# A change to a kernel

A Trainium2 kernel in raw Bass. Each change is traced through the code before it is run; then its result is given, and at the end why.

## The inputs

From the reference program:

~~~python
D_MODEL = 1024
BATCH = 1
SEQ = 512
DEPTH = 1
HEAD_DIM = 64
ATT_Q_HEADS = 8
ATT_KV_HEADS = 2
ATT_GROUP = ATT_Q_HEADS // ATT_KV_HEADS
WINDOW = 128
ROPE_THETA = 10000.0
SGU_HEADS = 8
SGU_CHUNK = 128
ATT_WIDTH = ATT_Q_HEADS * HEAD_DIM
KV_WIDTH = ATT_KV_HEADS * HEAD_DIM
SGU_WIDTH = SGU_HEADS * HEAD_DIM
MIX_WIDTH = ATT_WIDTH + SGU_WIDTH
IN_COLS = ATT_WIDTH + 2 * KV_WIDTH + 2 * SGU_WIDTH
SPLITS = (ATT_WIDTH, ATT_WIDTH + KV_WIDTH, ATT_WIDTH + 2 * KV_WIDTH,
          ATT_WIDTH + 2 * KV_WIDTH + SGU_WIDTH)
PEER_HEADS = 8
PEER_N_KEYS = 128
PEER_N_EXPERTS = PEER_N_KEYS * PEER_N_KEYS
PEER_TOPK = 16
PEER_QDIM = 256
PEER_TOKEN_BLOCK = 128
EPS = 1e-6
kernel_name = "hybrid_sgu_swa_sink_peer_block"
_drawn_inputs = setup_inputs
def setup_inputs(seed: int = 0) -> dict:
    key = jax.random.key(seed)
    ks = jax.random.split(key, 24)
    f32 = jnp.float32
    L, D = DEPTH, D_MODEL
    nrm = lambda k, shape, s: jax.random.normal(k, shape, f32) * s
    gain = lambda k, shape: 1.0 + 0.05 * jax.random.normal(k, shape, f32)
    return {
        "x": jax.random.normal(ks[0], (BATCH, SEQ, D), f32),
        "c": jax.random.normal(ks[1], (BATCH, D), f32),
        "w_ada": nrm(ks[2], (L, D, 6 * D), 0.5 * D ** -0.5),
        "b_ada": nrm(ks[3], (L, 6 * D), 0.02),
        "g_pre_mix": gain(ks[4], (L, D)),
        "g_post_mix": gain(ks[5], (L, D)),
        "g_pre_ffn": gain(ks[6], (L, D)),
        "g_post_ffn": gain(ks[7], (L, D)),
        "w_in": nrm(ks[8], (L, D, IN_COLS), D ** -0.5),
        "w_s": nrm(ks[9], (L, SGU_HEADS, SGU_CHUNK, SGU_CHUNK), SGU_CHUNK ** -0.5),
        "b_s": 1.0 + nrm(ks[10], (L, SGU_HEADS, SGU_CHUNK), 0.02),
        "sgu_ln_g": gain(ks[11], (L, SGU_HEADS, HEAD_DIM)),
        "sgu_ln_b": nrm(ks[12], (L, SGU_HEADS, HEAD_DIM), 0.02),
        "sinks": nrm(ks[13], (L, ATT_Q_HEADS), 0.5),
        "g_att_out": gain(ks[14], (L, ATT_WIDTH)),
        "g_sgu_out": gain(ks[15], (L, SGU_WIDTH)),
        "w_out": nrm(ks[16], (L, MIX_WIDTH, D), MIX_WIDTH ** -0.5),
        "w_query": nrm(ks[17], (L, D, PEER_HEADS * PEER_QDIM), D ** -0.5),
        "sub_keys": nrm(ks[18], (L, PEER_HEADS, 2, PEER_N_KEYS, PEER_QDIM // 2), (PEER_QDIM // 2) ** -0.5),
        "expert_down": nrm(ks[19], (L, PEER_N_EXPERTS, D), D ** -0.5),
        "expert_up": nrm(ks[20], (L, PEER_N_EXPERTS, D), PEER_HEADS ** -0.5),
    }
def setup_inputs(seed=0):
    import zlib
    import numpy as np
    out = dict(_drawn_inputs(seed))
    spreads = {}
    factors = {'g_post_ffn': 4.131, 'b_s': 3.058, 'sgu_ln_b': 3.895, 'sinks': 7.413}
    for name, (base, spread) in spreads.items():
        noise = np.random.default_rng([zlib.crc32(name.encode()), seed]).standard_normal(out[name].shape)
        drawn = base * np.exp(spread * noise) if base else spread * noise
        out[name] = __import__('jax').numpy.asarray(drawn.astype(out[name].dtype))
    for name, factor in factors.items():
        out[name] = (out[name] * factor).astype(out[name].dtype)
    return out
~~~

## The kernel

This version passes the check below. Parts that the changes do not touch are left out, as marked.

~~~python
from contextlib import ExitStack
import numpy as np
import concourse.bass as bass
from concourse import mybir
from concourse.alu_op_type import AluOpType as ALU
F32 = mybir.dt.float32
BF16 = mybir.dt.bfloat16
U32 = mybir.dt.uint32
ACT = mybir.ActivationFunctionType
AX_X = mybir.AxisListType.X
P = 128
D, SEQ = 1024, 512
NB = SEQ // P
KD = D // P
HD = 64
QH, KVH = 8, 2
GROUP = QH // KVH
SGU_H = 8
ATT_W, KV_W, SGU_W = QH * HD, KVH * HD, SGU_H * HD
IN_COLS = ATT_W + 2 * KV_W + 2 * SGU_W
TK_IN_W = {NB - 2: (0, 1), NB - 1: (4, 5)}
PROJ = [(0, ATT_W), (ATT_W, 2 * KV_W), (ATT_W + 2 * KV_W, SGU_W), (ATT_W + 2 * KV_W + SGU_W, SGU_W)]
PH, TOPK, NKEY = 8, 16, 128
HP = PH * 2
DENSE_B = 2
DT = DENSE_B * P
GATHER_B = NB - DENSE_B
UNITS = GATHER_B * PH
TILES = NKEY
TILES_UNIT = TILES // UNITS
HALF_T = TILES // GATHER_B
BATCH = 8
BATCHES = DT // BATCH
TRING = 4
EPS = 1e-6
MASKED = -1e30
REMOVED = -3e38
RING = 4
PARTS = TOPK // RING
WRING = 6
ADA_CHUNKS = 6 * KD
# ... lines 42 to 72 left out
def bank_turns(names):
    return {name: (n % 2, n // 2) for n, name in enumerate(names)}
def matmul_uses():
    out = []
    for stage, b in steps():
        if stage in ("ADA_COL", "ADA_ROW"):
            out += [("ada", b, half) for half in range(2)]
        elif stage == "P":
            out += [("proj", b, c) for c in range(len(PROJ))]
        elif stage == "W":
            out += [("y", b, half) for half in range(2)]
        elif stage == "Q":
            out += [("query", 4 * b + j) for j in range(4)] + [("score", b, tb) for tb in range(2)]
    return bank_turns(out)
# ... lines 87 to 116 left out
def hybrid_block(nc, x, cols, rows, w_ada, w_in, w_s, b_s, sinks, w_out, w_query, keys, down, up,
                 down_tiles, cos_tab, sin_tab, masks, ident_in, iota_in, out):
    MM, TR = matmul_uses(), transpose_uses()
    x1_dram = nc.dram_tensor("x1_kept", (NB, P, D), F32, kind="Internal").ap()
    with ExitStack() as ctx:
        def sb(name, shape, dt=F32):
            return ctx.enter_context(nc.sbuf_tensor(name, shape, dt))
        def psum(name, shape):
            return ctx.enter_context(nc.psum_tensor(name, shape, F32))
        def sem(name):
            return ctx.enter_context(nc.semaphore(name))
        W = sb("W", [P, KD * IN_COLS + KD * D])
# ... lines 129 to 131 left out
        def from_w(n):
            w_at[0] += n
            return W[:, w_at[0] - n:w_at[0]]
# ... lines 135 to 139 left out
        chosen = from_w(2 * DT)
        gates_d = from_w(DT)
        index = from_w(UNITS * TOPK).bitcast(U32)
        gates = from_w(UNITS * TOPK)
        assert w_at[0] <= 2816
        keys_sb = W[:, 2816:2816 + HP * P].rearrange("p (h n) -> p h n", h=HP)
        qhT = W[:, 4864:4864 + 2 * 4 * 2 * P].rearrange("p (r h n) -> p r h n", r=2, h=4)
        scores_d = W[:, 6912:6912 + DENSE_B * HP * P]
        hot_j = W[:, 2816:2816 + 2 * BATCH * P].rearrange("p (r t j) -> p r t j", r=2, t=BATCH)
        hot_i = W[:, 4864:4864 + 2 * BATCH * HALF_T].rearrange("p (r t i) -> p r t i", r=2, t=BATCH)
        x1_dense = W[:, 2816:2816 + DENSE_B * D].rearrange("p (b n) -> p b n", b=DENSE_B)
        gate_mat = W[:, 6144:6144 + DT * HALF_T].rearrange("p (t i) -> p t i", t=DT)
        wring = sb("wring", [P, WRING, KD, P])
        x_sb = sb("x_sb", [P, NB, D])
        h2T = sb("h2T", [P, 2, KD, 2 * P])
# ... lines 155 to 162 left out
        WORK = 15488
        work = sb("work", [P, WORK])
        at = [0]
        def take(n):
            at[0] += n
            assert at[0] <= WORK, at[0]
            return work[:, at[0] - n:at[0]]
# ... lines 170 to 214 left out
        iota = sb("iota", [P, P])
# ... lines 216 to 230 left out
        tr = psum("tr", [P, 2, 512])
# ... lines 232 to 299 left out
        best_d_ready = sem("best_d_ready")
        gate_exp_d = sem("gate_exp_d")
        chosen_ready = sem("chosen_ready")
        hot_ready = sem("hot_ready")
        gate_full = sem("gate_full")
        gate_stored = sem("gate_stored")
        act_full = sem("act_full")
        tile_gelu = sem("tile_gelu")
        weights_ready = sem("weights_ready")
        tile_done = sem("tile_done")
# ... lines 310 to 333 left out
        act_chain = sem("act_chain")
        pool_chain = sem("pool_chain")
        def linker(eng, chain):
            n = [0]
            def link(ins):
                n[0] += 1
                ins.then_inc(chain, 1)
                eng.wait_ge(chain, n[0])
            return link
        N_CONSTS = 13
        block = ctx.enter_context(nc.Block())
        @block.sync
        def _(sp):
            USED = chunk_signals(MM)
            def chunk_free(n):
                bank, turn = USED[n]
                if bank is None:
                    sp.wait_ge(chunk_used, turn)
                else:
                    sp.wait_ge(mm_full[bank], turn + 1)
            def chunk(n, source):
                if n >= WRING:
                    chunk_free(n - WRING)
                sp.dma_start(wring[:, n % WRING], source).then_inc(chunk_in[n % WRING], 16)
# ... lines 358 to 363 left out
            sp.dma_start(mask_sb, masks[:, P:3 * P]).then_inc(consts_in, 16)
            sp.dma_start(iota[:], iota_in).then_inc(consts_in, 16)
            sp.dma_start(bs_sb[:], b_s).then_inc(consts_in, 16)
            sp.dma_start(sink_sb[:], sinks.partition_broadcast(P)).then_inc(consts_in, 16)
# ... lines 368 to 404 left out
            with sp.Fori(0, TILES // TRING, 1) as i:
                for r in range(TRING):
# ... lines 407 to 409 left out
                                 ).then_inc(tile_down_in[r], 16)
                    sp.wait_ge(tile_done, n + 1)
                    sp.dma_start(tile_up[r], up[bass.ds(n * P, P), :]).then_inc(tile_up_in[r], 16)
            sp.wait_ge(gate_full, 2 + GATHER_B * BATCHES)
            for b in range(DENSE_B):
                sp.dma_start(x1_dense[:, b], x1_dram[b]).then_inc(x1_dense_in, 16)
            sp.wait_ge(dense_out, DENSE_B)
# ... lines 417 to 420 left out
        def _(pool):
            link = linker(pool, pool_chain)
            link(nc.gpsimd.memset(halves[:], -0.5))
            def rsqrt(ready, done, n, at_, width=1):
                pool.wait_ge(ready, n)
                nc.gpsimd.tensor_tensor(at_, at_, halves[:, 0:1].to_broadcast([P, width]),
                                        ALU.pow).then_inc(done, 1)
# ... lines 428 to 440 left out
            pool.wait_ge(mixer_dve, 1)
            def gather(table, ring, free, arrived, r, side, first):
                pool.wait_ge(free, first + r + 1)
                pool.sem_inc(issue_ok, 1)
                nc.gpsimd.indirect_dma_start(
                    ring[:, r % RING], None, table,
                    bass.IndirectOffsetOnAxis(ap=staged[:, side, r:r + 1], axis=0),
                ).then_inc(arrived[r % RING], 16)
# ... lines 449 to 463 left out
        def _(act):
# ... lines 465 to 467 left out
            def scale_shift(key, out_of, gain_of, shift_of, done):
                bank, turn = TR[key]
                act.wait_ge(tr_full[bank], turn + 1)
                for j in range(4):
                    k = 4 * key[-1] + j
                    shift = shift_of(k) if shift_of else 0.0
                    last = nc.scalar.activation(out_of(k), tr[:, bank, j * P:(j + 1) * P],
                                                ACT.Identity if shift_of else ACT.Copy,
                                                bias=shift, scale=gain_of(k))
                link(last)
                act.sem_inc(tr_free[bank], 1)
                act.sem_inc(done, 1)
# ... lines 480 to 498 left out
            for stage, b in steps():
                if stage == "N":
                    act.wait_ge(x_in, 16 * (b + 1))
                    if b:
                        bank, turn = TR["x", b - 1, 1]
                        act.wait_ge(tr_full[bank], turn + 1)
                        act.wait_ge(x_ms, b)
                    nc.scalar.activation(junk, x_sb[:, b], ACT.Square, accum_out=st[:, 1:2]).then_inc(x_squared, 1)
                    act.wait_ge(x_rs, b + 1)
                    nc.scalar.activation(xn, x_sb[:, b], ACT.Copy, scale=st[:, 0:1]).then_inc(xn_ready, 1)
                elif stage == "T":
                    act.wait_ge(mod_ready, 2)
# ... lines 511 to 551 left out
                elif stage == "O":
# ... lines 553 to 566 left out
                    nc.scalar.activation(yn[:, 512:1024], u_sb[:, b % 2], ACT.Copy,
                                         scale=st[:, 3:4]).then_inc(mix_ready, 1)
                elif stage == "F1":
                    act.wait_ge(x1_ready, b + 1)
                    nc.scalar.activation(junk, x_sb[:, b], ACT.Square, accum_out=st[:, 9:10]).then_inc(x1_squared, 1)
                    act.wait_ge(x1_rs, b + 1)
                    nc.scalar.activation(xn2, x_sb[:, b], ACT.Copy, scale=st[:, 8:9]).then_inc(xn2_ready, 1)
                elif stage == "F2":
                    act.wait_ge(mod_ready, 4)
# ... lines 576 to 583 left out
            def h2_rows(b):
                for part in range(2):
                    bank, turn = TR["h2", b, part]
                    act.wait_ge(tr_full[bank], turn + 1)
                    link(nc.scalar.activation(h2[:, b % 2, part * 512:(part + 1) * 512], tr[:, bank, :], ACT.Copy))
                    act.sem_inc(tr_free[bank], 1)
                act.sem_inc(h2_ready, 1)
# ... lines 591 to 595 left out
            def gate_softmax(unit):
                act.wait_ge(best_ready, unit + 1)
                nc.scalar.activation(gate_e[:], best_v[:], ACT.Exp, bias=gate_s[:, 0:1],
                                     accum_out=gate_s[:, 1:2]).then_inc(gate_exp, 1)
            def store_gates(half):
                if half:
                    act.wait_ge(weights_ready, half * HALF_T)
                with act.Fori(0, BATCHES // 2, 1) as i:
                    for side in range(2):
                        n = i * 2 + (side + half * BATCHES)
                        act.wait_ge(gate_full, n + 3)
                        nc.scalar.activation(
                            gate_mat[:, bass.ds(i * (2 * BATCH) + side * BATCH, BATCH)],
                            tr[:, side].rearrange("p (t i) -> p t i", t=BATCH), ACT.Copy).then_inc(gate_stored, 1)
            def tile_activations(unit, t):
                act.wait_ge(act_full, unit * TILES_UNIT + t + 1 + TRING)
                act.wait_ge(tile_done, unit * TILES_UNIT + t + 1)
                nc.scalar.activation(weights[:, t % TRING], mm[:, t % 2, 0:DT], ACT.Gelu).then_inc(tile_gelu, 1)
            def experts(unit, more):
                for part in range(PARTS):
                    tile_activations(unit, 2 * part)
                    act.wait_ge(down_free, unit * TOPK + (part + 2) * RING)
                    nc.scalar.activation(gelus[:, part], dots[:, part], ACT.Gelu).then_inc(gelu_ready, 1)
                    tile_activations(unit, 2 * part + 1)
                if more:
                    gate_softmax(unit + 1)
            gate_softmax(0)
            for b in range(GATHER_B):
                store_gates(b)
                with act.Fori(0, PH - 1, 1) as h:
                    experts(h + b * PH, True)
                experts(b * PH + PH - 1, b < GATHER_B - 1)
                act.wait_ge(y2_ready, b + 1)
                link(nc.scalar.activation(square_junk, acc[:, 0],
                                          ACT.Square, accum_out=fin[:, 0:1]))
                nc.scalar.activation(fin[:, 1:2], fin[:, 0:1], ACT.Sqrt, bias=eps_sb[:],
                                     scale=1.0 / D).then_inc(y2_rms, 1)
                act.wait_ge(out_ready, b + 1)
                act.dma_start(out[(DENSE_B + b) * P:(DENSE_B + b + 1) * P, :], acc[:, 1]).then_inc(out_done, 16)
                if b < GATHER_B - 1:
                    act.wait_ge(out_done, 16 * (b + 1))
                    act.dma_start(acc[:, 1], x1_dram[DENSE_B + b + 1]).then_inc(x1_back, 16)
            act.wait_ge(tile_done, TRING + TILES)
            for b in range(DENSE_B):
                for half in range(2):
# ... lines 641 to 644 left out
            nc.scalar.activation(soft_d[:, 0, 6:8], soft_d[:, 0, 4:6], ACT.Sqrt, bias=eps_sb[:],
                                 scale=1.0 / D).then_inc(dense_rms, 1)
        @block.vector
        def _(dve):
            link = linker(dve, dve_chain)
            V = nc.vector
            link(V.memset(eps_sb[:], EPS))
            dve.wait_ge(consts_in, 16 * N_CONSTS)
            dve.wait_ge(c_ready, 1)
            V.tensor_copy(c_rows, c_act[:].unsqueeze(2).broadcast_to([P, KD, P])).then_inc(c_rows_ready, 1)
            link(V.tensor_tensor(wsT, wsT, causal.unsqueeze(1).broadcast_to([P, SGU_H, P]), ALU.mult))
            dve.sem_inc(wsT_ready, 1)
            def mean_square(squared, ready, n, source, target, width, count):
                dve.wait_ge(squared, n)
                V.tensor_scalar(target, source, 1.0 / count, EPS, ALU.mult, ALU.add).then_inc(ready, 1)
            def scale_shift(key, out_of, gain_of, shift_of, done):
                bank, turn = TR[key]
                dve.wait_ge(tr_full[bank], turn + 1)
                for j in range(4):
                    k = 4 * key[-1] + j
                    shift = shift_of(k) if shift_of else 0.0
                    last = V.tensor_scalar(out_of(k), tr[:, bank, j * P:(j + 1) * P], gain_of(k), shift,
                                           ALU.mult, ALU.add)
                link(last)
                dve.sem_inc(tr_free[bank], 1)
                dve.sem_inc(done, 1)
# ... lines 671 to 686 left out
            def ada_row(v, gain, factor):
                for half in range(2):
                    bank, turn = MM["ada", v, half]
                    cols_ = slice(half * 512, (half + 1) * 512)
                    dve.wait_ge(mm_full[bank], turn + 1)
                    link(V.tensor_tensor(gain[:, cols_], mm[:, bank, :], gain[:, cols_], ALU.add))
                    dve.sem_inc(mm_free[bank], 1)
                    link(V.tensor_tensor(gain[:, cols_], gain[:, cols_], factor[:, cols_], ALU.mult))
# ... lines 695 to 724 left out
            def top_sums(best, signal):
# ... lines 726 to 733 left out
                if signal:
                    dve.drain().then_inc(best_ready, 1)
                else:
                    dve.drain()
                V.max_index(best_j[:, 8:16], best[:, 8:16], cand)
                dve.drain()
            def chosen_keys(target):
                V.tensor_scalar(pos_u[:, 0], best_j[:], 4, None, ALU.logical_shift_right)
                V.tensor_scalar(pos_u[:, 1], best_j[:], TOPK - 1, None, ALU.bitwise_and)
                dve.drain()
                V.tensor_copy(pos_f[:], pos_u[:])
                dve.drain()
                V.tensor_tensor(onehot, iota[:, 0:TOPK].unsqueeze(1).broadcast_to([P, 2 * TOPK, TOPK]),
                                pos_f[:].rearrange("p a k -> p (a k)").unsqueeze(2).broadcast_to([P, 2 * TOPK, TOPK]),
                                ALU.is_equal)
                dve.drain()
                hot4 = onehot.rearrange("p (a k) j -> p a k j", a=2)
                V.tensor_tensor(hot4, hot4, top_f[:].unsqueeze(2).broadcast_to([P, 2, TOPK, TOPK]), ALU.mult)
                dve.drain()
                V.tensor_reduce(target, hot4, AX_X, ALU.add)
                dve.drain()
            def expert_numbers(unit):
                V.scalar_tensor_tensor(expert_f[:], sel[:, 0], float(NKEY), sel[:, 1], ALU.mult, ALU.add)
                dve.drain()
                V.tensor_copy(index[:, bass.ds(unit * TOPK, TOPK)], expert_f[:]).then_inc(index_ready, 1)
            def gate_values(unit):
                dve.wait_ge(gate_exp, unit + 1)
                V.reciprocal(gate_s[:, 2:3], gate_s[:, 1:2])
                dve.drain()
                V.tensor_scalar(gates[:, bass.ds(unit * TOPK, TOPK)], gate_e[:], gate_s[:, 2:3], None, ALU.mult)
                dve.drain()
            chosen4 = chosen.rearrange("p (a m) -> p a m", a=2)
            def top_dense(unit):
                dve.wait_ge(scores_ready, unit // 4 + 1)
                n = unit % DENSE_B * PH + unit // DENSE_B
                first = n * 2 * P
                top_keys([scores_d[:, first + p * P:first + (p + 1) * P] for p in range(2)])
                top_sums(best_d[:, n], False)
                chosen_keys(chosen4[:, :, n * TOPK:(n + 1) * TOPK])
            def dense_gates():
                u = DENSE_B * PH
                link(V.tensor_copy(soft_d[:, 0], best_d[:, :, 0]))
                V.tensor_tensor(best_d, best_d, soft_d[:, 0].unsqueeze(2).broadcast_to([P, u, TOPK]),
                                ALU.subtract).then_inc(best_d_ready, 1)
                dve.wait_ge(gate_exp_d, 1)
                link(V.tensor_reduce(soft_d[:, 0], best_d, AX_X, ALU.add))
                link(V.reciprocal(soft_d[:, 1], soft_d[:, 0]))
                V.tensor_tensor(gates_d.rearrange("p (u k) -> p u k", u=u), best_d,
                                soft_d[:, 1].unsqueeze(2).broadcast_to([P, u, TOPK]), ALU.mult
                                ).then_inc(chosen_ready, 1)
            for stage, b in steps():
# ... lines 785 to 908 left out
                if (stage, b) == ("F2", NB - 1):
                    dve.sem_inc(mixer_dve, 1)
                    dve.wait_ge(mixer_pe, 1)
                    dve.wait_ge(mixer_act, 1)
                    V.tensor_copy(c_rows2, c_act[:].unsqueeze(2).broadcast_to([P, KD, P])).then_inc(c_rows_ready, 1)
            def transposed_gates():
                for n, (target, width) in enumerate(((chosen, 4 * P), (gates_d, 2 * P))):
                    bank, turn = TR["onehot", n]
                    dve.wait_ge(tr_full[bank], turn + 1)
                    link(V.tensor_copy(target, tr[:, bank, 0:width]))
                    dve.sem_inc(tr_free[bank], 1)
            def one_hot_rows(half):
                with dve.Fori(0, BATCHES // 2, 1) as i:
                    for side in range(2):
                        n = i * 2 + (side + half * BATCHES)
                        t0 = i * (2 * BATCH) + side * BATCH
                        dve.wait_ge(gate_full, n + 1)
                        V.tensor_tensor(hot_i[:, side],
                                        iota[:, half * HALF_T:(half + 1) * HALF_T].unsqueeze(1)
                                        .broadcast_to([P, BATCH, HALF_T]),
                                        chosen[:, bass.ds(t0, BATCH)].unsqueeze(2).broadcast_to([P, BATCH, HALF_T]),
                                        ALU.is_equal)
                        for t in range(BATCH):
                            V.tensor_scalar(hot_j[:, side, t], iota[:], chosen[:, bass.ds(t0 + (DT + t), 1)],
                                            gates_d[:, bass.ds(t0 + t, 1)], ALU.is_equal, ALU.mult)
                        dve.drain().then_inc(hot_ready, 1)
            def dot_products(unit, b, part):
                for r in range(RING):
                    dve.wait_ge(down_in[r], unit * (16 * PARTS) + 16 * (part + 1))
                    dve.wait_ge(down_free, unit * TOPK + (part + 1) * RING + r - 1)
                    V.tensor_tensor_reduce(out=dot_junk[:, r % 2], in0=down_ring[:, r], in1=h2[:, b],
                                           scale=1.0, scalar=0.0, op0=ALU.mult, op1=ALU.add,
                                           accum_out=dots[:, part, r:r + 1]).then_inc(down_free, 1)
            def weighted_rows(unit, part):
                dve.wait_ge(gelu_ready, unit * PARTS + part + 1)
                V.tensor_tensor(coef[:, part], gelus[:, part],
                                gates[:, bass.ds(unit * TOPK + part * RING, RING)], ALU.mult)
                dve.drain()
                for r in range(RING):
                    dve.wait_ge(up_in[r], unit * (16 * PARTS) + 16 * (part + 1))
                    dve.wait_ge(up_free, unit * TOPK + (part + 1) * RING + r)
                    V.scalar_tensor_tensor(acc[:, 0], up_ring[:, r], coef[:, part, r:r + 1], acc[:, 0],
                                           ALU.mult, ALU.add).then_inc(up_free, 1)
            def tile_weights(unit, h, t):
                dve.wait_ge(tile_gelu, unit * TILES_UNIT + t + 1)
                V.tensor_tensor(weights[:, t % TRING], weights[:, t % TRING],
                                gate_mat[:, :, bass.ds(h * TILES_UNIT + t, 1)].rearrange("p t o -> p (t o)"),
                                ALU.mult).then_inc(weights_ready, 1)
            def experts(b, h, more):
                unit = h + b * PH
                for part in range(PARTS):
                    dot_products(unit, b, part)
                    tile_weights(unit, h, 2 * part)
                    if more and part == 0:
                        V.tensor_copy(key_s.rearrange("p a n -> p (a n)"),
                                      scores[:, bass.ds((unit + 1) * (2 * P), 2 * P)])
                        dve.drain()
                        top_keys([key_s[:, p] for p in range(2)])
                    if more and part == 1:
                        top_sums(best_v, True)
                    if more and part == 2:
                        chosen_keys(sel[:])
                        expert_numbers(unit + 1)
                    weighted_rows(unit, part)
                    tile_weights(unit, h, 2 * part + 1)
                if more:
                    gate_values(unit + 1)
            dve.sem_inc(down_free, RING)
# ... lines 977 to 982 left out
            gate_values(0)
            transposed_gates()
            link(V.memset(zeros, 0.0))
            for b in range(GATHER_B):
                one_hot_rows(b)
                link(V.memset(acc[:, 0], 0.0))
                dve.wait_ge(h2_ready, b + 1)
                dve.wait_ge(gate_stored, 2 + (b + 1) * BATCHES)
                with dve.Fori(0, PH - 1, 1) as h:
                    experts(b, h, True)
                experts(b, PH - 1, b < GATHER_B - 1)
                dve.drain().then_inc(y2_ready, 1)
                dve.wait_ge(y2_rms, b + 1)
                link(V.reciprocal(fin[:, 2:3], fin[:, 1:2]))
# ... lines 997 to 1014 left out
        def _(pe):
            T = nc.tensor
            chunks = [0]
            n_actT = [0]
            def fill(uses, free, key):
                bank, turn = uses[key]
                if turn:
                    pe.wait_ge(free[bank], turn)
                return bank
            def chunk():
                n = chunks[0]
                chunks[0] += 1
                pe.wait_ge(chunk_in[n % WRING], 16 * (n // WRING + 1))
                return wring[:, n % WRING]
            def transpose4(key, source):
                bank = fill(TR, tr_free, key)
                for j in range(4):
                    last = T.transpose(tr[:, bank, j * P:(j + 1) * P], source(j), ident[:])
                last.then_inc(tr_full[bank], 1)
            def actT_in():
                n_actT[0] += 1
                pe.wait_ge(actT_dve, n_actT[0])
                pe.wait_ge(actT_act, n_actT[0])
            def query(group):
                half, g = group // 4, group % 4
                if g == 0:
                    pe.wait_ge(h2T_dve, DENSE_B if half == 0 else NB)
                    pe.wait_ge(h2T_act, DENSE_B if half == 0 else NB)
                    pe.wait_ge(keys_in, 16)
                for j in range(4):
# ... lines 1045 to 1058 left out
            for stage, b in steps():
                if stage in ("ADA_COL", "ADA_ROW"):
                    pe.wait_ge(c_rows_ready, 2 if b == GT2 else 1)
                    left = c_rows2 if b == GT2 else c_rows
                    for half in range(2):
                        bank = fill(MM, mm_free, ("ada", b, half))
                        for m in range(4):
                            w = chunk()
                            for k in range(KD):
                                last = T.matmul(mm[:, bank, m * P:(m + 1) * P], left[:, k], w[:, k],
                                                start=(k == 0), stop=(k == KD - 1))
                            last.then_inc(chunk_used if m < 3 else mm_full[bank], 1)
                elif stage == "T":
                    pe.wait_ge(xn_ready, b + 1)
# ... lines 1073 to 1153 left out
                    bank, turn = TR["ffn", NB - 1, 1]
                    pe.wait_ge(tr_full[bank], turn + 1)
                    pe.sem_inc(mixer_pe, 1)
            def gate_matrix(half):
                with pe.Fori(0, BATCHES // 2, 1) as i:
                    for side in range(2):
                        n = i * 2 + (side + half * BATCHES)
                        pe.wait_ge(hot_ready, n + 1)
                        pe.wait_ge(gate_stored, n + 1)
                        for t in range(BATCH):
                            last = T.matmul(tr[:, side, t * HALF_T:(t + 1) * HALF_T], hot_j[:, side, t],
                                            hot_i[:, side, t], start=True, stop=True)
                        last.then_inc(gate_full, 1)
            def tile_products(slot, arrived, bank):
                pe.wait_ge(tile_down_in[slot], arrived)
                for k in range(KD):
                    last = T.matmul(mm[:, bank, 0:DT], tile_down[slot][:, k], h2T[:, 0, k],
                                    start=(k == 0), stop=(k == KD - 1))
                last.then_inc(act_full, 1)
            def tile_sums(unit, t):
                slot = t % TRING
                pe.wait_ge(weights_ready, unit * TILES_UNIT + t + 1)
                pe.wait_ge(tile_up_in[slot], unit * (16 * TILES_UNIT // TRING) + 16 * (t // TRING + 1))
                for b in range(DENSE_B):
                    for half in range(2):
                        last = T.matmul(y_bank[b][half], weights[:, slot, b * P:(b + 1) * P],
                                        tile_up[slot][:, half * 512:(half + 1) * 512], start=False, stop=False,
                                        skip_group_check=True)
                last.then_inc(tile_done, 1)
            def experts(unit, ahead):
                for t in range(TILES_UNIT):
                    if t < ahead:
                        pe.wait_ge(tile_gelu, unit * TILES_UNIT + t + 1)
                        nxt = t + 2
                        tile_products(nxt % TRING,
                                      unit * (16 * TILES_UNIT // TRING) + 16 * (nxt // TRING + 1), t % 2)
                    tile_sums(unit, t)
            for b in range(DENSE_B, NB):
                for part in range(2):
                    transpose4(("h2", b, part), lambda j: h2T[:, 1, 4 * part + j, (b % 2) * P:(b % 2 + 1) * P])
# ... lines 1194 to 1211 left out
            pe.wait_ge(sgu_free, NB)
            pe.sem_inc(gate_full, 2)
            pe.sem_inc(gate_stored, 2)
            gate_matrix(0)
            for b in range(DENSE_B):
                for half in range(2):
                    T.matmul(y_bank[b][half], zeros, h2T[:, 0, 0:2].rearrange("p k n -> p (k n)"),
                             start=True, stop=False, skip_group_check=True)
            for n in range(2):
                tile_products(n, 16, n)
            for b in range(GATHER_B):
                if b:
                    gate_matrix(b)
                with pe.Fori(0, PH - 1, 1) as h:
                    experts(h + b * PH, TILES_UNIT)
                experts(b * PH + PH - 1, TILES_UNIT if b < GATHER_B - 1 else TILES_UNIT - 2)
def kernel(x, c, w_ada, b_ada, g_pre_mix, g_post_mix, g_pre_ffn, g_post_ffn, w_in, w_s, b_s, sgu_ln_g,
           sgu_ln_b, sinks, g_att_out, g_sgu_out, w_out, w_query, sub_keys, expert_down, expert_up):
    import concourse.bacc as bacc
    from concourse.bass_utils import run_bass_kernel_spmd
    f = lambda a: np.ascontiguousarray(np.asarray(a))
    def columns(v):
        return f(v).reshape(-1, P).T
    def chunks(w):
        w = f(w)
        return np.ascontiguousarray(w.reshape(KD, P, -1, P).transpose(2, 1, 0, 3))
    half = HD // 2
    inv = np.float32(10000.0) ** (-np.arange(half, dtype=np.float32) / np.float32(half))
    ang = np.arange(SEQ, dtype=np.float32)[:, None] * inv[None, :]
    cos, sin = np.cos(ang), np.sin(ang)
    by_block = lambda t: np.ascontiguousarray(t.reshape(NB, P, HD).transpose(1, 0, 2), dtype=np.float32)
    q, s = np.arange(P)[:, None], np.arange(P)[None, :]
    masks = np.concatenate([
        (q <= s).astype(np.float32),
        np.where(s > q, 0.0, MASKED).astype(np.float32),
        np.where(s <= q, 0.0, MASKED).astype(np.float32),
    ], axis=1)
    mod_rows = f(b_ada)[0].reshape(6, D)
    arrays = {
        "x": f(x)[0],
        "cols": np.ascontiguousarray(np.concatenate([
            columns(f(c)[0]), columns(f(b_ada)[0]), columns(f(g_pre_mix)[0]), columns(f(g_pre_ffn)[0]),
            columns(f(g_att_out)[0]), columns(f(g_sgu_out)[0])], axis=1)),
        "rows": np.concatenate([mod_rows[GT1], f(g_post_mix)[0], mod_rows[GT2], f(g_post_ffn)[0],
                                f(sgu_ln_g)[0].reshape(-1), f(sgu_ln_b)[0].reshape(-1)]),
        "w_ada": chunks(f(w_ada)[0]),
        "w_in": f(w_in)[0],
        "w_s": np.ascontiguousarray(f(w_s)[0].transpose(2, 0, 1)),
        "b_s": np.ascontiguousarray(f(b_s)[0].T),
        "sinks": np.ascontiguousarray(f(sinks)[0].reshape(KVH, 2, 2).transpose(0, 2, 1).reshape(-1)),
        "w_out": f(w_out)[0],
        "w_query": chunks(f(w_query)[0]),
        "keys": np.ascontiguousarray(f(sub_keys)[0].reshape(HP, NKEY, P).transpose(2, 0, 1)),
        "down": f(expert_down)[0],
        "up": f(expert_up)[0],
        "down_tiles": np.ascontiguousarray(f(expert_down)[0].reshape(TILES, P, KD, P).transpose(0, 3, 2, 1)),
        "cos_tab": by_block(np.concatenate([cos, cos], axis=1)),
        "sin_tab": by_block(np.concatenate([-sin, sin], axis=1)),
        "masks": masks,
        "ident_in": np.eye(P, dtype=np.float32),
        "iota_in": np.ascontiguousarray(np.broadcast_to(np.arange(P, dtype=np.float32), (P, P))),
    }
    nc = bacc.Bacc("TRN2", target_bir_lowering=False, num_devices=1)
    aps = [nc.dram_tensor(f"in_{n}", a.shape, mybir.dt.from_np(a.dtype), kind="ExternalInput").ap()
           for n, a in arrays.items()]
    out = nc.dram_tensor("out_0", (SEQ, D), F32, kind="ExternalOutput").ap()
    hybrid_block(nc, *aps, out)
    r = run_bass_kernel_spmd(nc, [{f"in_{n}": a for n, a in arrays.items()}], core_ids=[0])
    return r.results[0]["out_0"].reshape(1, SEQ, D)
~~~

## The check

Each version is built for the chip and then run in the instruction-level simulator with its race detector on. The run must end, and the outputs must be finite and agree with the reference within bounds. A version can fail by a data race, a semaphore race, a deadlock, NaN or inf, wrong values, a read of memory that it has not written, or a refusal by the build. The simulator fills memory that was never written with NaN and refuses most reads of bytes that still belong to an earlier tile. The race detector takes semaphore waits and drains, with what follows from them, as order. Queue order serves between TensorE's matmuls and transposes, except in the row-tile case below; on another engine it does not order a compute instruction's write after an earlier compute instruction's read, whatever the distance. It also counts as data races, when nothing orders them, two engines on one PSUM bank and 32-partition quadrant, reads included; two matmuls from different row tiles of one tiling mode into one bank and quadrant; and two Pool instructions in which different Q7 cores both read or both write the same 16 partitions, the cores being counted from each operand's start partition. A wait on an engine's compute instruction covers its earlier compute instructions. Most reads of SBUF or PSUM bytes last written under another tensor's name are refused, padding included.

## Change 1, to the kernel above

~~~diff
--- before.py
+++ after.py
@@ -28,9 +28,13 @@
 UNITS = GATHER_B * PH
 TILES = NKEY
 TILES_UNIT = TILES // UNITS
-HALF_T = TILES // GATHER_B
+QUARTERS = 4
+QUNITS = UNITS // QUARTERS
+QT = TILES // QUARTERS
 BATCH = 8
+SHARE = 4
 BATCHES = DT // BATCH
+assert BATCHES == QUNITS * TILES_UNIT
 TRING = 4
 EPS = 1e-6
 MASKED = -1e30
@@ -145,10 +149,21 @@
         keys_sb = W[:, 2816:2816 + HP * P].rearrange("p (h n) -> p h n", h=HP)
         qhT = W[:, 4864:4864 + 2 * 4 * 2 * P].rearrange("p (r h n) -> p r h n", r=2, h=4)
         scores_d = W[:, 6912:6912 + DENSE_B * HP * P]
-        hot_j = W[:, 2816:2816 + 2 * BATCH * P].rearrange("p (r t j) -> p r t j", r=2, t=BATCH)
-        hot_i = W[:, 4864:4864 + 2 * BATCH * HALF_T].rearrange("p (r t i) -> p r t i", r=2, t=BATCH)
+        at_w = [2816]
+        def at_keys(n):
+            at_w[0] += n
+            assert at_w[0] <= 6144
+            return W[:, at_w[0] - n:at_w[0]]
+        hot_j = at_keys(BATCH * P).bitcast(BF16).rearrange("p (r t j) -> p r t j", r=2, t=BATCH)
+        hot_i = at_keys(3 * BATCH * QT).bitcast(BF16).rearrange("p (r a t i) -> p r a t i", r=2, a=3, t=BATCH)
+        first_hot = at_keys(BATCH * QT).rearrange("p (t i) -> p t i", t=BATCH)
+        gate_rest = at_keys(DT)
+        gate_parts = at_keys(3 * DT // 2).bitcast(BF16).rearrange("p (a t) -> p a t", a=3)
+        far = at_keys(BATCH * P // 2).bitcast(BF16)
+        key_now = at_keys(2 * BATCH).rearrange("p (r t) -> p r t", r=2)
+        one = at_keys(1)
         x1_dense = W[:, 2816:2816 + DENSE_B * D].rearrange("p (b n) -> p b n", b=DENSE_B)
-        gate_mat = W[:, 6144:6144 + DT * HALF_T].rearrange("p (t i) -> p t i", t=DT)
+        gate_mat = W[:, 6144:6144 + DT * 2 * QT].rearrange("p (t i) -> p t i", t=DT)
         wring = sb("wring", [P, WRING, KD, P])
         x_sb = sb("x_sb", [P, NB, D])
         h2T = sb("h2T", [P, 2, KD, 2 * P])
@@ -300,7 +315,9 @@
         best_d_ready = sem("best_d_ready")
         gate_exp_d = sem("gate_exp_d")
         chosen_ready = sem("chosen_ready")
-        hot_ready = sem("hot_ready")
+        key_now_ready = sem("key_now_ready")
+        hot_i_ready = sem("hot_i_ready")
+        hot_j_ready = sem("hot_j_ready")
         gate_full = sem("gate_full")
         gate_stored = sem("gate_stored")
         act_full = sem("act_full")
@@ -410,7 +427,7 @@
                                  ).then_inc(tile_down_in[r], 16)
                     sp.wait_ge(tile_done, n + 1)
                     sp.dma_start(tile_up[r], up[bass.ds(n * P, P), :]).then_inc(tile_up_in[r], 16)
-            sp.wait_ge(gate_full, 2 + GATHER_B * BATCHES)
+            sp.wait_ge(gate_full, 2 + QUARTERS * BATCHES)
             for b in range(DENSE_B):
                 sp.dma_start(x1_dense[:, b], x1_dram[b]).then_inc(x1_dense_in, 16)
             sp.wait_ge(dense_out, DENSE_B)
@@ -597,34 +614,59 @@
                 act.wait_ge(best_ready, unit + 1)
                 nc.scalar.activation(gate_e[:], best_v[:], ACT.Exp, bias=gate_s[:, 0:1],
                                      accum_out=gate_s[:, 1:2]).then_inc(gate_exp, 1)
-            def store_gates(half):
-                if half:
-                    act.wait_ge(weights_ready, half * HALF_T)
-                with act.Fori(0, BATCHES // 2, 1) as i:
-                    for side in range(2):
-                        n = i * 2 + (side + half * BATCHES)
-                        act.wait_ge(gate_full, n + 3)
-                        nc.scalar.activation(
-                            gate_mat[:, bass.ds(i * (2 * BATCH) + side * BATCH, BATCH)],
-                            tr[:, side].rearrange("p (t i) -> p t i", t=BATCH), ACT.Copy).then_inc(gate_stored, 1)
+            def second_key_rows(n, side, tokens):
+                act.wait_ge(key_now_ready, n + 1)
+                act.wait_ge(hot_j_ready, n + 1)
+                for t in range(tokens):
+                    last = nc.scalar.activation(far[:, t * P:(t + 1) * P], iota[:], ACT.Square,
+                                                bias=key_now[:, side, t:t + 1], scale=-1.0)
+                link(last)
+                nc.scalar.activation(hot_j[:, side, 0:tokens].rearrange("p t j -> p (t j)"), far[:, 0:tokens * P],
+                                     ACT.Relu, bias=one, scale=-1.0).then_inc(hot_j_ready, 1)
+            def store_gates(n, side, quarter, t0):
+                act.wait_ge(gate_full, n + 3)
+                nc.scalar.activation(
+                    gate_mat[:, bass.ds(t0, BATCH), quarter % 2 * QT:(quarter % 2 + 1) * QT],
+                    tr[:, side, 0:BATCH * QT].rearrange("p (t i) -> p t i", t=BATCH), ACT.Copy
+                ).then_inc(gate_stored, 1)
             def tile_activations(unit, t):
                 act.wait_ge(act_full, unit * TILES_UNIT + t + 1 + TRING)
                 act.wait_ge(tile_done, unit * TILES_UNIT + t + 1)
                 nc.scalar.activation(weights[:, t % TRING], mm[:, t % 2, 0:DT], ACT.Gelu).then_inc(tile_gelu, 1)
-            def experts(unit, more):
+            def gate_step(q, i, t):
+                if q == QUARTERS - 1:
+                    return
+                n = i * TILES_UNIT + (t + (q + 1) * BATCHES)
+                second_key_rows(n, t % 2, BATCH)
+                if t:
+                    store_gates(n - 1, (t - 1) % 2, q + 1, i * (TILES_UNIT * BATCH) + (t - 1) * BATCH)
+                if t == TILES_UNIT - 1:
+                    store_gates(n, t % 2, q + 1, i * (TILES_UNIT * BATCH) + t * BATCH)
+            def experts(q, i, more):
+                unit = i + q * QUNITS
                 for part in range(PARTS):
                     tile_activations(unit, 2 * part)
+                    gate_step(q, i, 2 * part)
                     act.wait_ge(down_free, unit * TOPK + (part + 2) * RING)
                     nc.scalar.activation(gelus[:, part], dots[:, part], ACT.Gelu).then_inc(gelu_ready, 1)
                     tile_activations(unit, 2 * part + 1)
+                    gate_step(q, i, 2 * part + 1)
                 if more:
                     gate_softmax(unit + 1)
             gate_softmax(0)
+            act.sem_inc(hot_j_ready, 1)
+            with act.Fori(0, BATCHES // 2, 1) as i:
+                for side in range(2):
+                    second_key_rows(i * 2 + side, side, SHARE)
+                for side in range(2):
+                    store_gates(i * 2 + side, side, 0, i * (2 * BATCH) + side * BATCH)
             for b in range(GATHER_B):
-                store_gates(b)
-                with act.Fori(0, PH - 1, 1) as h:
-                    experts(h + b * PH, True)
-                experts(b * PH + PH - 1, b < GATHER_B - 1)
+                for q in (2 * b, 2 * b + 1):
+                    if q:
+                        act.wait_ge(weights_ready, q * QT)
+                    with act.Fori(0, QUNITS - q % 2, 1) as i:
+                        experts(q, i, True)
+                experts(q, QUNITS - 1, b < GATHER_B - 1)
                 act.wait_ge(y2_ready, b + 1)
                 link(nc.scalar.activation(square_junk, acc[:, 0],
                                           ACT.Square, accum_out=fin[:, 0:1]))
@@ -917,21 +959,35 @@
                     dve.wait_ge(tr_full[bank], turn + 1)
                     link(V.tensor_copy(target, tr[:, bank, 0:width]))
                     dve.sem_inc(tr_free[bank], 1)
-            def one_hot_rows(half):
-                with dve.Fori(0, BATCHES // 2, 1) as i:
-                    for side in range(2):
-                        n = i * 2 + (side + half * BATCHES)
-                        t0 = i * (2 * BATCH) + side * BATCH
-                        dve.wait_ge(gate_full, n + 1)
-                        V.tensor_tensor(hot_i[:, side],
-                                        iota[:, half * HALF_T:(half + 1) * HALF_T].unsqueeze(1)
-                                        .broadcast_to([P, BATCH, HALF_T]),
-                                        chosen[:, bass.ds(t0, BATCH)].unsqueeze(2).broadcast_to([P, BATCH, HALF_T]),
-                                        ALU.is_equal)
-                        for t in range(BATCH):
-                            V.tensor_scalar(hot_j[:, side, t], iota[:], chosen[:, bass.ds(t0 + (DT + t), 1)],
-                                            gates_d[:, bass.ds(t0 + t, 1)], ALU.is_equal, ALU.mult)
-                        dve.drain().then_inc(hot_ready, 1)
+            def split_gates():
+                V.tensor_copy(gate_rest, gates_d)
+                dve.drain()
+                for part in range(3):
+                    V.tensor_copy(gate_parts[:, part], gate_rest)
+                    dve.drain()
+                    if part < 2:
+                        V.tensor_tensor(gate_rest, gate_rest, gate_parts[:, part], ALU.subtract)
+                        dve.drain()
+            def first_key_rows(n, side, quarter, t0, share):
+                dve.wait_ge(gate_full, n + 1)
+                V.tensor_copy(key_now[:, side], chosen[:, bass.ds(t0 + DT, BATCH)]).then_inc(key_now_ready, 1)
+                V.tensor_tensor(first_hot, iota[:, quarter * QT:(quarter + 1) * QT].unsqueeze(1)
+                                .broadcast_to([P, BATCH, QT]),
+                                chosen[:, bass.ds(t0, BATCH)].unsqueeze(2).broadcast_to([P, BATCH, QT]),
+                                ALU.is_equal)
+                dve.drain()
+                V.tensor_tensor(hot_i[:, side], first_hot.unsqueeze(1).broadcast_to([P, 3, BATCH, QT]),
+                                gate_parts[:, :, bass.ds(t0, BATCH)].unsqueeze(3)
+                                .broadcast_to([P, 3, BATCH, QT]), ALU.mult)
+                if share < BATCH:
+                    V.tensor_tensor(hot_j[:, side, share:], iota[:].unsqueeze(1).broadcast_to([P, BATCH - share, P]),
+                                    key_now[:, side, share:].unsqueeze(2).broadcast_to([P, BATCH - share, P]),
+                                    ALU.is_equal)
+                dve.drain().then_inc(hot_i_ready, 1)
+            def gate_step(q, i, t):
+                if q < QUARTERS - 1:
+                    first_key_rows(i * TILES_UNIT + (t + (q + 1) * BATCHES), t % 2, q + 1,
+                                   i * (TILES_UNIT * BATCH) + t * BATCH, BATCH)
             def dot_products(unit, b, part):
                 for r in range(RING):
                     dve.wait_ge(down_in[r], unit * (16 * PARTS) + 16 * (part + 1))
@@ -949,16 +1005,18 @@
                     dve.wait_ge(up_free, unit * TOPK + (part + 1) * RING + r)
                     V.scalar_tensor_tensor(acc[:, 0], up_ring[:, r], coef[:, part, r:r + 1], acc[:, 0],
                                            ALU.mult, ALU.add).then_inc(up_free, 1)
-            def tile_weights(unit, h, t):
-                dve.wait_ge(tile_gelu, unit * TILES_UNIT + t + 1)
+            def tile_weights(q, i, t):
+                dve.wait_ge(tile_gelu, i * TILES_UNIT + (q * QT + t + 1))
                 V.tensor_tensor(weights[:, t % TRING], weights[:, t % TRING],
-                                gate_mat[:, :, bass.ds(h * TILES_UNIT + t, 1)].rearrange("p t o -> p (t o)"),
+                                gate_mat[:, :, bass.ds(i * TILES_UNIT + (q % 2 * QT + t), 1)].rearrange("p t o -> p (t o)"),
                                 ALU.mult).then_inc(weights_ready, 1)
-            def experts(b, h, more):
-                unit = h + b * PH
+            def experts(q, i, more):
+                unit = i + q * QUNITS
                 for part in range(PARTS):
-                    dot_products(unit, b, part)
-                    tile_weights(unit, h, 2 * part)
+                    gate_step(q, i, 2 * part)
+                    dot_products(unit, q // 2, part)
+                    tile_weights(q, i, 2 * part)
+                    gate_step(q, i, 2 * part + 1)
                     if more and part == 0:
                         V.tensor_copy(key_s.rearrange("p a n -> p (a n)"),
                                       scores[:, bass.ds((unit + 1) * (2 * P), 2 * P)])
@@ -970,7 +1028,7 @@
                         chosen_keys(sel[:])
                         expert_numbers(unit + 1)
                     weighted_rows(unit, part)
-                    tile_weights(unit, h, 2 * part + 1)
+                    tile_weights(q, i, 2 * part + 1)
                 if more:
                     gate_values(unit + 1)
             dve.sem_inc(down_free, RING)
@@ -983,14 +1041,20 @@
             gate_values(0)
             transposed_gates()
             link(V.memset(zeros, 0.0))
+            dve.wait_ge(gate_full, 1)
+            V.memset(one, 1.0)
+            split_gates()
+            with dve.Fori(0, BATCHES // 2, 1) as i:
+                for side in range(2):
+                    first_key_rows(i * 2 + side, side, 0, i * (2 * BATCH) + side * BATCH, SHARE)
             for b in range(GATHER_B):
-                one_hot_rows(b)
                 link(V.memset(acc[:, 0], 0.0))
                 dve.wait_ge(h2_ready, b + 1)
-                dve.wait_ge(gate_stored, 2 + (b + 1) * BATCHES)
-                with dve.Fori(0, PH - 1, 1) as h:
-                    experts(b, h, True)
-                experts(b, PH - 1, b < GATHER_B - 1)
+                for q in (2 * b, 2 * b + 1):
+                    dve.wait_ge(gate_stored, 2 + (q + 1) * BATCHES)
+                    with dve.Fori(0, QUNITS - q % 2, 1) as i:
+                        experts(q, i, True)
+                experts(q, QUNITS - 1, b < GATHER_B - 1)
                 dve.drain().then_inc(y2_ready, 1)
                 dve.wait_ge(y2_rms, b + 1)
                 link(V.reciprocal(fin[:, 2:3], fin[:, 1:2]))
@@ -1154,16 +1218,15 @@
                     bank, turn = TR["ffn", NB - 1, 1]
                     pe.wait_ge(tr_full[bank], turn + 1)
                     pe.sem_inc(mixer_pe, 1)
-            def gate_matrix(half):
-                with pe.Fori(0, BATCHES // 2, 1) as i:
-                    for side in range(2):
-                        n = i * 2 + (side + half * BATCHES)
-                        pe.wait_ge(hot_ready, n + 1)
-                        pe.wait_ge(gate_stored, n + 1)
-                        for t in range(BATCH):
-                            last = T.matmul(tr[:, side, t * HALF_T:(t + 1) * HALF_T], hot_j[:, side, t],
-                                            hot_i[:, side, t], start=True, stop=True)
-                        last.then_inc(gate_full, 1)
+            def gate_products(n, side):
+                pe.wait_ge(hot_i_ready, n + 1)
+                pe.wait_ge(hot_j_ready, n + 2)
+                pe.wait_ge(gate_stored, n + 1)
+                for t in range(BATCH):
+                    for part in range(3):
+                        last = T.matmul(tr[:, side, t * QT:(t + 1) * QT], hot_j[:, side, t], hot_i[:, side, part, t],
+                                        start=(part == 0), stop=(part == 2))
+                last.then_inc(gate_full, 1)
             def tile_products(slot, arrived, bank):
                 pe.wait_ge(tile_down_in[slot], arrived)
                 for k in range(KD):
@@ -1180,13 +1243,16 @@
                                         tile_up[slot][:, half * 512:(half + 1) * 512], start=False, stop=False,
                                         skip_group_check=True)
                 last.then_inc(tile_done, 1)
-            def experts(unit, ahead):
+            def experts(q, i, ahead):
+                unit = i + q * QUNITS
                 for t in range(TILES_UNIT):
                     if t < ahead:
                         pe.wait_ge(tile_gelu, unit * TILES_UNIT + t + 1)
                         nxt = t + 2
                         tile_products(nxt % TRING,
                                       unit * (16 * TILES_UNIT // TRING) + 16 * (nxt // TRING + 1), t % 2)
+                    if q < QUARTERS - 1:
+                        gate_products(i * TILES_UNIT + (t + (q + 1) * BATCHES), t % 2)
                     tile_sums(unit, t)
             for b in range(DENSE_B, NB):
                 for part in range(2):
@@ -1212,7 +1278,9 @@
             pe.wait_ge(sgu_free, NB)
             pe.sem_inc(gate_full, 2)
             pe.sem_inc(gate_stored, 2)
-            gate_matrix(0)
+            with pe.Fori(0, BATCHES // 2, 1) as i:
+                for side in range(2):
+                    gate_products(i * 2 + side, side)
             for b in range(DENSE_B):
                 for half in range(2):
                     T.matmul(y_bank[b][half], zeros, h2T[:, 0, 0:2].rearrange("p k n -> p (k n)"),
@@ -1220,11 +1288,10 @@
             for n in range(2):
                 tile_products(n, 16, n)
             for b in range(GATHER_B):
-                if b:
-                    gate_matrix(b)
-                with pe.Fori(0, PH - 1, 1) as h:
-                    experts(h + b * PH, TILES_UNIT)
-                experts(b * PH + PH - 1, TILES_UNIT if b < GATHER_B - 1 else TILES_UNIT - 2)
+                for q in (2 * b, 2 * b + 1):
+                    with pe.Fori(0, QUNITS - q % 2, 1) as i:
+                        experts(q, i, TILES_UNIT)
+                experts(q, QUNITS - 1, TILES_UNIT if b < GATHER_B - 1 else TILES_UNIT - 2)
 def kernel(x, c, w_ada, b_ada, g_pre_mix, g_post_mix, g_pre_ffn, g_post_ffn, w_in, w_s, b_s, sgu_ln_g,
            sgu_ln_b, sinks, g_att_out, g_sgu_out, w_out, w_query, sub_keys, expert_down, expert_up):
     import concourse.bacc as bacc
~~~

### Trace

1. Hunks in order.
- Constants: QUARTERS=4, QUNITS=4, QT=32, SHARE=4, with assert 32 == 4·8.
- W region: hot_j and hot_i become bf16; first_hot, gate_rest, gate_parts, far, key_now and one are new; gate_mat keeps 64 columns per token as two 32-wide halves.
- Semaphores: hot_ready gives way to key_now_ready, hot_i_ready and hot_j_ready.
- SP: final gate_full target becomes 2+4·32 = 130.
- ACT: second_key_rows, store_gates per batch, gate_step, a prologue loop, quarter loops.
- DVE: split_gates, first_key_rows, gate_step, quarter indexing in tile_weights, main loops.
- PE: gate_products with three bf16 products per token into tr, a prologue loop, quarter loops.

2. Does the W region fit? From 2816: hot_j 1024, hot_i 768, first_hot 256, gate_rest 256, gate_parts 384, far 512, key_now 16, one 1. The sum is 3217, so the end is 6033, under 6144. gate_mat is 256·64 = 16384 words from 6144, ending at 22528, which is 8·1792+8·1024. The bf16 shapes agree: 2·8·128 = 2048, 2·3·8·32 = 1536, 3·256 = 768, and 1024 for far.

3. Can the x1_dense load at 2816..4864 hit live data? It covers hot_j, hot_i and first_hot. SP waits for gate_full 130, the increment of product 127, which itself waited for hot_i_ready and hot_j_ready of that batch. Every reader and writer there is finished.

4. Are the values right? far is Square(key − iota): 0, 1, 4 and up. bf16 rounding leaves 0 and 1 exact. Relu(1 − far) is 1 only at equality. The gates are split into three bf16 parts, each multiplied by 0 or 1, and both matmul operands are bf16. Accuracy stays near fp32.

5. Does start=True damage a neighbouring token in tr? It clears bits of the bank, not data. Part 0 sets the bits of its 32 columns, parts 1 and 2 add, and the next token starts only after the group is complete. Eight tokens fill 256 of 512 columns. No partial sum is lost.

6. Bank conflict on tr? Product n waits `gate_stored, n + 1`; with the offset of 2 this means stores through n−2, the same side. Store n waits `gate_full, n + 3`, products through n. Simultaneous work is on the other bank.

7. Reuse of hot_j, hot_i and key_now: DVE waits `gate_full, n + 1`, so product n−2 is complete, and that product waited for `hot_j_ready, n + 2` of its batch, after ACT's reads of key_now. For n=0 and 1 the initial 2 passes. ACT writes hot_j only after key_now_ready n+1, signalled behind the DVE wait. The DVE share reads key_now after a drain. `one` is written before the first key_now copy on DVE, and ACT's wait on that copy covers it.

8. gate_mat halves: in quarter q, ACT stores quarter q+1 into the half read during q−1. It waits `weights_ready, q * QT` first: 32, 64, 96. DVE waits `gate_stored, 2 + (q + 1) * 32` before reading. Both directions are ordered.

9. Deadlock? At q=0, i=0, t=0, n=32: DVE needs gate_full 33, hence product 30, done in the prologue. ACT's rows 32 then need key_now_ready 33, which DVE supplies before dot_products. PE product 32 needs stores through 30, done. Store 31 belongs to the prologue. At t=7, n=39: ACT stores 38 and then 39; PE issues product 39 after tile_gelu 8, which precedes on ACT. In the last quarter all three sides skip the step. Trip counts 4, 3+1, 4, 3+1 agree on the engines. No cycle appears.

10. Reuse of far: Square n overwrites bytes that Relu n−1 reads on the same queue. `act.wait_ge(hot_j_ready, n + 1)` with the seeded 1 requires Relus 0..n−1. This write after read is closed.

11. The other direction is Square then Relu inside second_key_rows: `link(last)` followed by the Relu reading `far[:, 0:tokens * P]`. What does link wait for? The printed helper does `n[0] += 1; ins.then_inc(chain, 1); eng.wait_ge(chain, n[0])`. n[0] is a Python integer, fixed when the body is traced. The new calls sit inside `with act.Fori(0, BATCHES // 2, 1) as i`, which traces its body once and runs it 16 times.

12. Let the chain stand at c before the loop. Side 0 waits c+1, side 1 waits c+2.
- Trip 0: Square raises it to c+1, wait c+1; then c+2, wait c+2. Both hold.
- Trip 1: the chain is already c+2. Side 0's wait for c+1 passes at once, without the new Square's increment. Side 1's wait for c+2 passes likewise.
- Trip 15: the chain is at least c+30 and the thresholds are still c+1 and c+2.

So from trip 1 nothing orders the Relu's read of far after the Squares that wrote it.

13. Does anything else close it? `hot_j_ready, n + 1` and `key_now_ready, n + 1` stand before the Squares. Between the last Square and the Relu there is only link: no drain and no counted wait. The Trainium skill's VectorE page records stale same-engine read-after-write without a semaphore, for a ScalarE accumulator output too, so ACT queue order gives no cover. Other in-loop waits shown carry i in the threshold, and DVE loops use drain; in the printed old code no ACT link sat in a Fori.

14. The quarter loops repeat this: each of eight traced steps has a fixed threshold far below the running count. After the loops, `link(nc.scalar.activation(square_junk, ...))` also waits for a count passed long before, so Sqrt reads fin[:, 0:1] unordered.

15. Could it be judged a semaphore race instead? All increments of act_chain come from ACT in order and the wait is merely already satisfied; the plain consequence is two unordered accesses to far. The definition of link on ACT is among omitted lines, but linker and act_chain are printed.

16. Forecast: space, arithmetic, banks and cross-engine counts hold. The fault met first is in the second trip of ACT's prologue loop, where Relu reads far while the Squares are ordered by nothing: a data race, on every schedule. The stale fin read would come later.

Verdict before the run: it fails with a data race (chance of passing: 6 in 100).

### Result

The version failed with a data race.

~~~text
RaceCondition: Single-core race (core 0)
READ(W) without proper synchronization with prior op WRITE(W) which is Activation instruction #220, but this READ is only synchronized with Activation instructions through #217.
Prior Instruction I-1403 : ACT Activation wait:S[hot_j_ready]>=R[Activation_tmp_1399] out=[dt.bfloat16@W_set+11008:[[45056, 128], [1, 128]]] in=[dt.float32@iota_set:[[128, 128], [1, 128]], dt.float32@W_set+6016:[[22528, 128], [1, 1]], -1, 0] func=ActivationFunctionType.Square 
Current Instruction I-1408 : ACT Activation wait:S[act_chain]>=93 out=[dt.bfloat16@W_set+5632:[[45056, 128], [1, 512]]] in=[dt.bfloat16@W_set+11008:[[45056, 128], [1, 512]], dt.float32@W_set+6032:[[22528, 128], [1, 1]], -1, 0] func=ActivationFunctionType.Relu  update:S[hot_j_ready]++1
~~~

## Trying a fix

Steps 11 to 14 found it. The Relu I-1408 reads `far` at W+11008 and carries the frozen `act_chain` threshold 93. The Square I-1403, instruction #220, wrote there, while that wait orders the Relu only behind #217. A threshold that follows `n` is missing.

~~~diff
--- before.py
+++ after.py
@@ -319,4 +319,5 @@
         hot_i_ready = sem("hot_i_ready")
         hot_j_ready = sem("hot_j_ready")
+        far_ready = sem("far_ready")
         gate_full = sem("gate_full")
         gate_stored = sem("gate_stored")
@@ -621,5 +622,6 @@
                     last = nc.scalar.activation(far[:, t * P:(t + 1) * P], iota[:], ACT.Square,
                                                 bias=key_now[:, side, t:t + 1], scale=-1.0)
-                link(last)
+                last.then_inc(far_ready, 1)
+                act.wait_ge(far_ready, n + 1)
                 nc.scalar.activation(hot_j[:, side, 0:tokens].rearrange("p t j -> p (t j)"), far[:, 0:tokens * P],
                                      ACT.Relu, bias=one, scale=-1.0).then_inc(hot_j_ready, 1)
~~~

Each batch raises `far_ready` once, on its last Square, so the wait for n + 1 holds the Relu behind every Square of batch n, from n = 0 to 127. With no link left in a loop, `act_chain` again matches its traced counts, which also orders the later `fin` read. The new risks are one more semaphore and a fault the first stop hid; the recounted banks, ring reuse and quarter hand-overs show none. Chance of passing: 88 in 100.

The patched version passed the check.

The run confirms that a threshold following `n` removes the race, and nothing hidden behind it failed; the patched version was not run on a chip. It cures the fault. One sentence of the try needs correcting: the `act_chain` wait is not what orders the Relu behind #217. By the printed order, #217 is the Relu of batch 1, two stores before Square #220, and `act.wait_ge(hot_j_ready, n + 1)` covers it; the frozen `act_chain` threshold of 93 counts only up to batch 0's last Square. The Relu needs all its Squares, so no order is surplus and nothing of the change is given up. No run tested the `fin` read alone. "With no link left in a loop" holds for the printed ACT lines; the left-out ones were guessed at.

## Why change 1 failed

The deciding rule comes from the check: a read after a write on one engine other than TensorE needs a semaphore wait or a drain, or what follows from them, that holds in every trip of the loop. A wait whose threshold is fixed at build time orders only the increments up to that count. Before the change no printed ACT link stood in a `Fori`, so each of the printed links was built once and run once.

The Trainium skill's VectorE page reports stale reads of this kind on one engine, a ScalarE accumulator output used as `scale` included. Here a whole stream passes from Square to Relu, and no run on a chip is shown, so harm there is possible but was not shown.

The trace in hindsight. The forecast was right. Steps 11 and 12 decided it, and they hold: the second trip's first side is the place where the check stopped. Step 13 excluded other cover, and holds as well. The message settles the doubt of step 15 in favour of a data race, and the addresses it gives for `far` and `one` agree with the layout summed in step 2. Step 15 left open how ACT defines `link`; the wait on `act_chain` in the message confirms it. The second fault, in step 14, was not reported, because the run stopped at the first. In the patched version no printed ACT link remains in a `Fori`, so the chain's counts match again as far as the printed lines show.

To carry over. When a change moves a chained-wait helper with a Python counter into a runtime loop such as `Fori`, check that its threshold grows with the loop register, or that another wait or a drain orders the pair in every trip. Otherwise the wait orders the first trip at most, and later uses of the same chain are outrun too.
